# A change to a kernel

A Trainium2 kernel in raw Bass. Each change is traced through the code before it is run; then its result is given, and at the end why.

## The inputs

From the reference program:

~~~python
D_MODEL = 1024
BATCH = 1
SEQ = 256
DEPTH = 2
N_EVEN = (DEPTH + 1) // 2
N_ODD = DEPTH // 2
DN_ALPHA = (2.0 * DEPTH) ** 0.25
DN_BETA = (8.0 * DEPTH) ** -0.25
LN_EPS = 1e-5
NEG = -1e30
Q_BLOCK = 128
GM_WIDTH = D_MODEL // 2
GM_GROUPS = 4
GM_GROUP_DIM = GM_WIDTH // GM_GROUPS
GM_CHUNK = 128
MLA_HEADS = 8
MLA_NOPE = 64
MLA_ROPE = 32
MLA_V = 64
MLA_Q_RANK = D_MODEL // 4
MLA_KV_RANK = D_MODEL // 8
ROPE_BASE = 10000.0
AB_IN = 2 * GM_WIDTH + MLA_Q_RANK + MLA_KV_RANK + MLA_ROPE
AB_MIX = GM_WIDTH + MLA_HEADS * MLA_V
AB_SPLITS = (GM_WIDTH, 2 * GM_WIDTH, 2 * GM_WIDTH + MLA_Q_RANK,
             2 * GM_WIDTH + MLA_Q_RANK + MLA_KV_RANK)
NSA_HEADS = 16
NSA_GROUPS = 2
NSA_HPG = NSA_HEADS // NSA_GROUPS
NSA_DH = 64
NSA_CMP_LEN = 32
NSA_CMP_STRIDE = 16
NSA_CMP_HIDDEN = 256
NSA_SEL_LEN = 64
NSA_TOPK = 8
NSA_SEL_QBLOCK = 64
NSA_WINDOW = 512
NSA_BRANCHES = 3
NSA_KV = NSA_GROUPS * NSA_DH
C_MIX = NSA_HEADS * NSA_DH
NSA_FORCE = 1e4
MOE_GROUPS = 4
def setup_inputs(seed=0):
    out = dict(first_inputs(seed))
    for name, value in second_inputs(seed + 1).items():
        if name != "x":
            out[name + "_2"] = value
    return out
def setup_inputs(seed=0):
    import zlib
    import numpy as np
    out = dict(_drawn_inputs(seed))
    spreads = {}
    factors = {'ab_gm_ln_b': 7.038,
     'ab_mla_q_norm': 5.566,
     'ab_mla_kv_norm': 3.625,
     'c_cmp_pos': 3.972,
     'c_gate_b': 5.108,
     'moe_b_rg': 5.027,
     'moe_b_re': 5.488,
     'norm_mix_2': 7.652,
     'norm_ffn_2': 3.483,
     'attn_q_norm_2': 8.0,
     'attn_k_norm_2': 8.0,
     'moe_b_rg_2': 7.678,
     'moe_b_re_2': 6.547,
     'final_norm_2': 2.834}
    for name, (base, spread) in spreads.items():
        noise = np.random.default_rng([zlib.crc32(name.encode()), seed]).standard_normal(out[name].shape)
        drawn = base * np.exp(spread * noise) if base else spread * noise
        out[name] = __import__('jax').numpy.asarray(drawn.astype(out[name].dtype))
    for name, factor in factors.items():
        out[name] = (out[name] * factor).astype(out[name].dtype)
    return out
~~~

## The kernel

This version passes the check below. Parts that the changes do not touch are left out, as marked.

~~~python
from contextlib import ExitStack
import numpy as np
import concourse.bass as bass
from concourse import mybir
F32 = mybir.dt.float32
I32 = mybir.dt.int32
ALU = mybir.AluOpType
ACT = mybir.ActivationFunctionType
AX = mybir.AxisListType
P = 128
D = 1024
TOK = 256
TT = TOK // P
# ... lines 14 to 19 stand in the diff
NE = NG * EPG
CAP = 32
SIDE = P // CAP
ROUNDS = NE // SIDE
MAXPASS = TOK // CAP
START = 1
UNITS = 12
CREDIT = 4
XSLOTS = 2
RUN = 2048
FN1, FN2 = D // 4, D // 2
# ... lines 31 to 33 left out
class Phase:
    def __init__(self, kind, layer, fn=0):
        self.kind, self.layer, self.fn = kind, layer, fn
        self.slot0 = 0
        self.moe = 0
        self.xt = 0
        self.h = 0
        self.ln = 0
        self.rms = 0
    def slots(self):
        if self.kind == "moe":
            return ROUNDS * moe_slots(self.fn)
# ... lines 46 to 57 stand in the diff
        def sem(name):
            return ctx.enter_context(nc.semaphore(name))
        ring = sb("ring", [P, RING, SLOT])
        X = sb("X", [P, TT, D])
        XT = sb("XT", [P, KC, TOK])
# ... lines 63 to 65 left out
        mod = sb("mod", [P, 6 * D])
# ... lines 67 to 72 left out
        work = sb("work", [P, 11248])
# ... lines 74 to 78 left out
        before = sb("before", [P, P])
# ... lines 80 to 84 left out
        half = sb("half", [P, 64])
        extra_f = sb("extra_f", [P, 4])
        extra_i = sb("extra_i", [1, 4, 2], I32)
        acc = ctx.enter_context(nc.psum_tensor("acc", [P, TT, D], F32))
        pa = ctx.enter_context(nc.psum_tensor("pa", [P, 2, 512], F32))
        pb = ctx.enter_context(nc.psum_tensor("pb", [P, 2, 512], F32))
# ... lines 91 to 97 stand in the diff
        xt_ready = sem("xt_ready")
        vec = sem("vec_step")
# ... lines 100 to 112 left out
        S = {}
# ... lines 114 to 117 left out
        class Link:
            def __init__(self, eng, s):
                self.eng, self.s, self.n = eng, s, 0
            def __call__(self, ins):
# ... lines 122 to 134 stand in the diff
            def __init__(self, t):
                self.t, self.at = t, 0
            def take(self, *shape, rows=P):
                n = 1
                for s in shape:
                    n *= s
                v = self.t[0:rows, self.at:self.at + n]
                self.at += n
                assert self.at <= self.t.shape[1], (self.at, self.t.shape)
                if len(shape) == 1:
                    return v
                names = " ".join(f"d{i}" for i in range(len(shape)))
                return v.rearrange(f"p ({names}) -> p {names}", **{f"d{i}": s for i, s in enumerate(shape) if i})
# ... lines 148 to 153 left out
        def input_wait(eng, ph, t=TT - 1):
            if ph.h == 0:
                eng.wait_ge(x_loaded, 16)
                eng.wait_ge(consts, CONSTS)
            else:
                eng.wait_ge(h_ready, TT * (ph.h - 1) + t + 1)
        def transpose_tensor(pe, src, ph=None):
            for t in range(TT):
                if ph:
                    input_wait(pe, ph, t)
                dst = by_chunk((pa, pb)[t])
# ... lines 165 to 181 left out
        class Tally:
            def __init__(self):
                self.n = 0
# ... lines 185 to 188 left out
        def pow_pool(pool, cols, eps=None):
# ... lines 190 to 195 left out
            else:
                pool.sem_inc(eps_added, 1)
            nc.gpsimd.tensor_tensor(x, x, half[:, 0:cols.stop - cols.start], ALU.pow).then_inc(rstd_ready, 1)
# ... lines 199 to 205 left out
        def ln_vector(dve, ph, link, mixed=False):
            dve.wait_ge(ln_loaded, 32 * (ph.ln + 1))
            v = nc.vector
            for t in range(TT):
# ... lines 210 to 219 left out
                link(v.scalar_tensor_tensor(x, x, mv[:, 0:1], gain[:, :], ALU.subtract, ALU.mult))
                rstd_wait(dve)
# ... lines 222 to 228 stand in the diff
            nc.scalar.activation(to, x, ACT.Square, scale=float(D) ** -0.5, accum_out=stat[:, col:col + 1]).then_inc(squared, 1)
            act.wait_ge(squared, squares.next())
            act.sem_inc(ready, 1)
        def squares_scalar(act, first, to=junk):
# ... lines 233 to 235 left out
        def scale_vector(dve, ln, link, which):
            dve.wait_ge(ln_loaded, 32 * (ln + 1))
            link(nc.vector.scalar_tensor_tensor(shift[:, :], mod_of(which + 1), 1.0, gain[:, :], ALU.add, ALU.mult))
            dve.sem_inc(ln_used, 1)
        def modulate_vector(dve, link, which, t, h):
# ... lines 241 to 253 left out
            last.then_inc(h_ready, 1)
            dve.wait_ge(h_ready, h)
# ... lines 256 to 267 left out
        area = Area(work)
        m_xg = XT[:, :, 0:P]
# ... lines 270 to 272 left out
        m_silu = area.take(512)
        m_hh = area.take(512)
# ... lines 275 to 288 stand in the diff
        xfreed = sem("xslot_freed")
        by_run = sem("source_by_run")
# ... lines 291 to 295 left out
        def moe_names(ph):
            if ph.fn == FN1:
                return a["moe_w_gate"][ph.layer], a["moe_w_up"][ph.layer], a["moe_w_down"][ph.layer]
            return a["moe_w1_2"][ph.layer], a["moe_w3_2"][ph.layer], a["moe_w2_2"][ph.layer]
# ... lines 300 to 343 left out
        def router_vector(dve, ph, link):
# ... lines 345 to 358 left out
            v.tensor_tensor(m_g[1], lg, bc(gmax.unsqueeze(2), [P, TT, NG]), ALU.subtract).then_inc(rexp_in, 1)
# ... lines 360 to 383 left out
            link(v.tensor_reduce(extra_f[:, 2:3], pb[:, 1, 0:NE], AX.X, ALU.max))
            link(v.tensor_scalar(m_s[:, 8:12, :].rearrange("p a b -> p (a b)")[:, 0:MAXPASS - 1], thresh[:, :], extra_f[:, 2:3], None, ALU.is_lt))
            link(v.tensor_reduce(extra_f[:, 0:1], m_s[:, 8:12, :].rearrange("p a b -> p (a b)")[:, 0:MAXPASS - 1], AX.X, ALU.add))
# ... lines 387 to 400 stand in the diff
            n = moe_slots(ph.fn)
            n_down = ph.fn // P
            rows = SLOT // (2 * SIDE * ph.fn)
            for i in range(n):
                dst = slot_of(i)
                wait_free(i)
                if i < n - n_down:
                    for m, w in enumerate((gate, up)):
                        h = ph.fn // FN1
                        per = moe_slots(ph.fn) - n_down
                        src = w[ex].rearrange("j (h p c r) f -> h c p j (r f)", h=h, p=P, r=rows)[i * h // per, i % (per // h)]
                        sp.dma_start(dst[:, m * SLOT // 2:(m + 1) * SLOT // 2].rearrange("p (j f) -> p j f", j=SIDE), src).then_inc(fills(i), inc)
                else:
                    for m in range(2):
                        c = i - (n - n_down)
                        src = down[bass.ds(g * SIDE + m * 2, 2)].rearrange("j (h p c) f -> h c p j f", p=P, c=2)[c // 2, c % 2]
                        sp.dma_start(dst[:, m * SLOT // 2:(m + 1) * SLOT // 2].rearrange("p (j f) -> p j f", j=2), src).then_inc(fills(i), inc)
# ... lines 418 to 432 stand in the diff
                    s0 = 4 * half + 2 * m
                    for q in range(KC // 2):
                        k = half * KC // 2 + q
                        for j in range(SIDE):
                            if q == 0 and j % 2 == 0:
                                wait_full(s0 + j // 2)
                            at = j % 2 * RUN + q * fn
                            last = nc.tensor.matmul(hbank[m][j * CAP:(j + 1) * CAP, :], m_xg[:, k, j * CAP:(j + 1) * CAP],
                                                    slot_of(s0 + j // 2)[:, at:at + fn], start=(k == 0), stop=(k == KC - 1))
                    last.then_inc(free[0], 2 * free[1])
        def whole_down_tensor(pe, ph, wait_full, free, slot_of):
            n_down = ph.fn // P
            n_up = moe_slots(ph.fn) - n_down
            for c in range(n_down):
                for h in range(2):
                    for j in range(SIDE):
# ... lines 449 to 451 left out
                        at = j % 2 * RUN + c % 2 * D + h * 512
                        last = nc.tensor.matmul(pa[j * CAP:(j + 1) * CAP, h, :], m_ht[:, c, j * CAP:(j + 1) * CAP],
                                                slot_of(i)[:, at:at + 512], start=(c == 0), stop=(c == n_down - 1))
                if c % 2:
                    last.then_inc(free[0], 2 * free[1])
        def round_tensor(pe, ph, r, t, wait_full, free, slot_of, whole=False):
            fn = ph.fn
            rows = SLOT // (2 * SIDE * fn)
            n_down = fn // P
            n_up = moe_slots(fn) - n_down
            xg_ps = pa[:, :, :].rearrange("p a (k c) -> p (a k) c", c=P)
            hbank = (pb[:, 0, 0:fn], pb[:, 1, 0:fn])
# ... lines 464 to 478 left out
            pe.wait_ge(r["xg_copied"], 2 * (t + 1) + START)
            if whole:
                whole_up_tensor(pe, ph, wait_full, free, slot_of, hbank)
            for c in range(0 if whole else n_up):
                wait_full(c)
                slot = slot_of(c).rearrange("p (m j r f) -> p m j r f", m=2, j=SIDE, r=rows)
                for q in range(rows):
                    k = c * rows + q
                    for m in range(2):
                        for j in range(SIDE):
                            last = nc.tensor.matmul(hbank[m][j * CAP:(j + 1) * CAP, :], m_xg[:, k, j * CAP:(j + 1) * CAP],
                                                    slot[:, m, j, q, :], start=(k == 0), stop=(k == KC - 1))
                last.then_inc(*free)
            pe.wait_ge(r["hh_ready"], t + 1 + START)
            for c in range(n_down):
                hh = m_hh[:, c // 2 * FN1:(c // 2 + 1) * FN1].rearrange("p (f c) -> p f c", c=2)[:, :, c % 2]
                last = nc.tensor.transpose(pb[:, 0, c * P:(c + 1) * P], hh, ident[:, :])
            last.then_inc(r["ht_ps"], 1)
            pe.wait_ge(r["ht_copied"], t + 1 + START)
            if whole:
                whole_down_tensor(pe, ph, wait_full, free, slot_of)
            for c in range(0 if whole else n_down):
                wait_full(n_up + c)
                slot = slot_of(n_up + c).rearrange("p (j f) -> p j f", j=SIDE)
                for h in range(2):
                    for j in range(SIDE):
                        last = nc.tensor.matmul(pa[j * CAP:(j + 1) * CAP, h, :], m_ht[:, c, j * CAP:(j + 1) * CAP],
                                                slot[:, j, h * 512:(h + 1) * 512], start=(c == 0), stop=(c == n_down - 1))
                last.then_inc(*free)
            pe.wait_ge(r["y_copied"], 2 * (t + 1) + START)
            for tt in range(TT):
                for h in range(2):
# ... lines 511 to 525 stand in the diff
            shape = [P, TT, SIDE, CAP]
            dve.wait_ge(r["rank_next"], t + START)
            dve.wait_ge(r["gathered"], t + START)
            one = m_p.rearrange("p t (j s) -> p t j s", j=SIDE)
            gated = m_pw.rearrange("p t (j s) -> p t j s", j=SIDE)
            v.tensor_tensor(one, bc(iota[:, :].unsqueeze(1).unsqueeze(1), shape),
                            bc(m_rank[:, :, ex].unsqueeze(3), shape), ALU.is_equal).then_inc(r["p_ready"], 1)
            dve.wait_ge(r["p_ready"], t + 1 + START)
            dve.wait_ge(r["pwt_ps"], t + START)
            v.tensor_tensor(gated, one, bc(m_w[:, :, ex].unsqueeze(3), shape), ALU.mult).then_inc(r["pw_ready"], 1)
            v.tensor_scalar(m_rank[:, :, ex], m_rank[:, :, ex], float(CAP), None, ALU.subtract).then_inc(r["rank_next"], 1)
            dve.wait_ge(r["gathered"], t + 1 + START)
            v.tensor_copy(m_xg[:, 4:8, :], pa[:, 1, :].rearrange("p (k c) -> p k c", c=P)).then_inc(r["xg_copied"], 1)
# ... lines 539 to 544 stand in the diff
            freed_all(dve)
# ... lines 546 to 577 stand in the diff
            unit = UNITS // n
            with pe.If(more > 0):
                pe.wait_ge(R[0]["y_copied"], 2 * ROUNDS * (ph.moe + 1) + START)
                with pe.Fori(0, more) as ps:
                    with pe.Fori(0, ROUNDS) as g:
# ... lines 583 to 594 stand in the diff
                eng.wait_ge(R[0]["added"], ROUNDS * (ph.moe + 1) + START)
            eng.wait_ge(extra_ready, ph.moe + 1)
            more = eng.value_load(extra_i[0:1, ph.moe, 0:1], min_val=0, max_val=MAXPASS - 1)
            base = eng.value_load(extra_i[0:1, ph.moe, 1:2], min_val=0, max_val=4 * (MAXPASS - 1))
            unit = UNITS // n
            with eng.If(more > 0):
                eng.wait_ge(R[0]["added"], ROUNDS * (ph.moe + 1) + START)
                eng.wait_ge(R[0]["rank_next"], ROUNDS * (ph.moe + 1) + START)
                with eng.Fori(0, more) as ps:
# ... lines 604 to 609 stand in the diff
                eng.wait_ge(R[1]["added"], (base + more) * ROUNDS + START)
        def tables_pool(pool, link):
# ... lines 612 to 614 left out
            g.memset(half[:, :], -0.5).then_inc(consts, 1)
# ... lines 616 to 630 left out
        MODC = 6 * D // 512
        CTXC = 2 * D // 512
        area = Area(work)
        area.at = 8208
# ... lines 635 to 639 left out
        part_copied, row_ps, row_copied, sel_ready = sem("part_copied"), sem("row_ps"), sem("row_copied"), sem("selectors_ready")
        work_free = sem("work_free")
        bias_loaded = sem("bias_loaded")
        rows_moved = [sem(f"rows_moved{i}") for i in range(2)]
        def rows_count(layer, n):
            done = 0
            for l in range(layer + 1):
                for m in range(n % 2, MODC if l < layer else n + 1, 2):
                    done += 32 if l == 0 and m < CTXC else 16
            return done
        def d_part(n, early):
            return work[:, 5120 + n % 2 * 512:5632 + n % 2 * 512] if n >= early else XT[:, 2 * (n % 2):2 * (n % 2) + 2, :].rearrange("p k c -> p (k c)")
        def w_mod_sync(sp, ph, layer):
# ... lines 653 to 659 stand in the diff
            nc.vector.memset(d_cond, 0.0).then_inc(cond_ready, 1)
# ... lines 661 to 669 left out
        def block_tensor(pe, ph, layer, n, early):
            if n == 0:
                pe.wait_ge(cond_silu, layer + 1)
            else:
# ... lines 674 to 680 stand in the diff
                    last = nc.tensor.matmul(d_bank[j * CAP:(j + 1) * CAP, :], d_cond[:, k, :], w[:, k, :], start=(r == 0), stop=(r == 1))
            last.then_inc(freed, 1)
        def block_scalar(act, ph, layer, n, early):
            act.wait_ge(freed, ph.slot_mod + n + 1)
            if n >= 2:
                act.wait_ge(rows_moved[n % 2], rows_count(layer, n - 2))
            nc.scalar.copy(d_part(n, early), d_bank).then_inc(part_copied, 1)
        def rows_pool(pool, layer, early):
            if layer:
                pool.wait_ge(row_ps, MODC + CTXC)
            pool.dma_start(mod_rows[64:64 + MODC, :], a["b_mod_2"][layer].rearrange("(n c) -> n c", c=512)).then_inc(bias_loaded, 16)
            for n in range(MODC):
                pool.wait_ge(part_copied, MODC * layer + n + 1)
                part = d_part(n, early)
                pool.dma_start(mod_rows[4 * n:4 * n + 4, :], part[0:P:CAP, :]).then_inc(rows_moved[n % 2], 16)
                if layer == 0 and n < CTXC:
                    pool.dma_start(mod_rows[48 + 4 * n:52 + 4 * n, :], part[1:P:CAP, :]).then_inc(rows_moved[n % 2], 16)
# ... lines 698 to 702 left out
        def mod_tensor(pe, ph):
            pe.wait_ge(bias_loaded, 16 * (ph.layer + 1))
            for n in (MODC - 2, MODC - 1):
                pe.wait_ge(rows_moved[n % 2], rows_count(ph.layer, n))
# ... lines 707 to 716 left out
        def mod_scalar(act, ph):
# ... lines 718 to 727 left out
            for i, n in enumerate(mod_blocks(ph)):
# ... lines 729 to 731 left out
                dst = mod[:, n * 512:(n + 1) * 512] if n < MODC else c_mod[:, (n - MODC) * 512:(n - MODC + 1) * 512]
                nc.scalar.copy(dst, mod_bank(i)).then_inc(row_copied, 1)
            if ph.layer == 0:
                squares_scalar(act, ph.x0 - TT, flat_xt)
        def weights_of(w, cols, kk, i):
# ... lines 737 to 743 stand in the diff
        area = Area(work)
        area.at = 6144
# ... lines 746 to 750 left out
        s_gated, s_out = sem("gated_inverse"), sem("heads_copied")
# ... lines 752 to 812 left out
        def att_vector(dve, ph, sp):
            n0, n = ph.att0, ph.natt
            v = nc.vector
            for i in range(n + 1):
# ... lines 817 to 831 left out
                if j >= 0:
# ... lines 833 to 836 left out
                    if sp["gate"]:
                        sums = sums.rearrange("p (t u) -> p t u", u=2)
                        v.tensor_tensor(sums, sums, sp["gate"](j), ALU.mult).then_inc(s_gated, 1)
                        dve.wait_ge(s_gated, j + 1)
                    for lo, k, width in sp["rows"]:
                        x = pair_rows(sp["e"][:, j % 2, :], lo, width)
                        last = v.tensor_tensor(x, x, bc(t_s[:, j % 2, k:k + 2].unsqueeze(2), [P, 2, width]), ALU.mult)
                    last.then_inc(s_norm, 1)
        def out_tensor(pe, ph, q0):
            pe.wait_ge(s_out, ph.out0 + ph.nout)
            for t in range(TT):
# ... lines 848 to 854 stand in the diff
                    if c == 3 and t == 1:
                        last.then_inc(freed, 1)
                if t == 0:
                    last.then_inc(mix_done, 1)
            last.then_inc(freed, 1)
            pe.wait_ge(freed, q0 + 2)
            pe.sem_inc(mix_done, 1)
        NH, HD, NKV = 16, 64, 4
        NKEY = 2 * TOK
        area = Area(work)
# ... lines 865 to 870 left out
        area.at = 8480
# ... lines 872 to 905 left out
        def gqa_tensor(pe, ph):
# ... lines 907 to 911 left out
            for k in range(KC):
# ... lines 913 to 919 stand in the diff
                    for h in range(2):
# ... lines 921 to 923 left out
                if k % 2:
                    last.then_inc(freed, 1)
# ... lines 926 to 928 left out
            pe.wait_ge(part_copied, MODC + G_EARLY)
# ... lines 930 to 962 left out
        def gqa_vector(dve, ph, link):
# ... lines 964 to 1025 left out
            own = keys[:, TT * NKV:, :]
# ... lines 1027 to 1035 left out
        area = Area(work)
# ... lines 1037 to 1104 left out
        GW = D // 2
        NGM = GW // P
        QR, KVR = D // 4, D // 8
        LAT = QR + KVR + ROPE
        AB_IN = 2 * GW + LAT
# ... lines 1110 to 1115 left out
        area = Area(work)
# ... lines 1117 to 1120 left out
        area.at = 8720
# ... lines 1122 to 1137 left out
        area = Area(work)
        area.at = 6144
# ... lines 1140 to 1182 left out
        def ab_tensor(pe, ph):
            transpose_tensor(pe, X, ph)
            pe.wait_ge(xt_ready, 2 * (ph.xt + 1))
            for k in range(KC):
# ... lines 1187 to 1193 stand in the diff
                                     start=(k == 0 and m % 2 == 0), stop=(k == KC - 1), skip_group_check=True)
                for t in range(TT):
                    lat = XT[:, k, t * P:(t + 1) * P]
                    nc.tensor.matmul(acc[:, t, 0:GW], lat, w[:, GW:2 * GW], **fl)
                    last = nc.tensor.matmul(acc[:, t, 512:512 + LAT], lat, w[:, 2 * GW:AB_IN], **fl)
                if k % 2:
                    last.then_inc(freed, 1)
# ... lines 1201 to 1230 left out
            for h in range(NM):
                for t in range(TT):
                    at = (h % 4) * TOK + t * P
                    nc.tensor.transpose(acc[0:HQ, h // 4, at:at + P], b_q[:, t, h, :], ident[:, :])
                    at = (h % 2) * TOK + t * P
# ... lines 1236 to 1272 left out
        def ab_vector(dve, ph, link):
# ... lines 1274 to 1297 left out
            junk = b_rot
# ... lines 1299 to 1361 left out
        SH, SG, SD = 16, 2, 64
        CL, CS = 32, 16
        NB = TOK // CS - CL // CS + 1
        HID = 256
        SQ = SH * SD
        C_IN = SQ + 6 * SG * SD + 3 * SH
        CC = CL * SD // P
# ... lines 1369 to 1374 left out
        area = Area(work)
# ... lines 1376 to 1398 left out
        def nsa_spec(extra=None):
# ... lines 1400 to 1406 left out
            def values(i, weights):
                pair, br = i // 2, i % 2
                g = 2 * pair // (SH // SG)
                dst = [acc[u * SD:(u + 1) * SD, 0, 0:TOK] for u in range(2)]
# ... lines 1411 to 1418 left out
            return dict(CAUSAL, scores=scores, values=values, masked=True, per_pair=2, extra=extra, out=XT,
                        pt=work[:, 9200:11248].rearrange("p (a c) -> p a c", a=2),
                        gate=lambda i: n_gate[:, :, (i % 2 + 1) * SH + i // 2 * 2:(i % 2 + 1) * SH + i // 2 * 2 + 2])
# ... lines 1422 to 1427 left out
        def nsa_pool(pool, ph):
            pool.wait_ge(phase_done, ph.i)
            for dst, src in ((n_w2[:, 0, :, :], a["c_w_ck2"][0].rearrange("(c p) n -> p c n", p=P)),
                             (n_w2[:, 1, :, :], a["c_w_cv2"][0].rearrange("(c p) n -> p c n", p=P)),
                             (n_pos, a["cmp_pos_cols"]), (n_gb, a["c_gate_b"][0].partition_broadcast(P))):
                pool.dma_start(dst, src).then_inc(small, 16)
            for dst, src in ((raw[:, :], a["cond"]), (early[:, :], a["norm_mix_2"][0].partition_broadcast(P)),
# ... lines 1435 to 1437 left out
                pool.dma_start(dst, src).then_inc(small, 16)
# ... lines 1439 to 1450 left out
            tile_pows(pool, None)
        def nsa_tensor(pe, ph):
# ... lines 1453 to 1459 stand in the diff
                w = w_of(k)
                end = dict(stop=(k == KC - 1), skip_group_check=True)
# ... lines 1462 to 1478 left out
            for k in range(KC):
                w = w_of(k)
                for t in range(TT):
                    last = nc.tensor.matmul(pa[:, t, 0:VW], XT[:, k, t * P:(t + 1) * P], w[:, C_IN - VW:C_IN], start=(k == 0), stop=(k == KC - 1))
                if k % 2:
                    last.then_inc(freed, 1)
# ... lines 1485 to 1491 stand in the diff
            pe.wait_ge(n_hcp, 1)
            for i in range(2):
# ... lines 1494 to 1553 left out
        def nsa_vector(dve, ph, link):
# ... lines 1555 to 1560 left out
            for i in range(2):
                for g in range(SG):
                    seen = pb[:, i, g * TOK:(g + 1) * TOK]
                    src = bass.AP(seen.tensor, seen.offset, [list(seen.ap[0]), [2, CC], [CS, NB]])
# ... lines 1565 to 1595 left out
            dve.sem_inc(n_pr, 1)
# ... lines 1597 to 1602 left out
        last_ph = plan[-1]
# ... lines 1604 to 1612 stand in the diff
                if ph.kind != "mod":
                    dict(ab=ab_sync, nsa=nsa_sync, gqa=gqa_sync, fourier=fourier_sync, moe=moe_sync)[ph.kind](sp, ph)
            for t in range(TT):
                if final:
                    sp.wait_ge(result_ready, t + 1)
                else:
                    sp.wait_ge(phase_done, len(plan))
# ... lines 1620 to 1622 left out
        def _(pool):
            tables_pool(pool, Link(pool, poo))
            for ph in plan:
                if ph.kind == "moe":
# ... lines 1627 to 1635 left out
                    tile_pows(pool, None if ph.fn == FN1 else RMS_EPS, context_pow if before_gqa else None)
                elif ph.kind != "mod":
                    dict(ab=ab_pool, nsa=nsa_pool, gqa=gqa_pool, fourier=fourier_pool)[ph.kind](pool, ph)
            if final:
                gain_pool(pool, last_ph.ln + 1, a["final_norm_2"])
# ... lines 1641 to 1648 stand in the diff
                    pe.sem_inc(s, START)
            for ph in plan:
# ... lines 1651 to 1656 left out
        def _(act):
            for ph in plan:
                if ph.kind == "moe":
                    if ph.fn == FN2:
                        squares_scalar(act, ph.x0 - TT)
                    if ph.fn == FN1:
                        by_run_scalar(act, ph, 0)
                    transpose_scalar(act, ph.xt, XT)
# ... lines 1665 to 1671 stand in the diff
                squares_scalar(act, last_ph.x0)
        @block.vector
        def _(dve):
# ... lines 1675 to 1678 left out
            for ph in plan:
# ... lines 1680 to 1686 stand in the diff
                        ln_vector(dve, ph, link)
# ... lines 1688 to 1690 left out
                elif ph.kind != "mod":
                    dict(ab=ab_vector, nsa=nsa_vector, gqa=gqa_vector, fourier=fourier_vector)[ph.kind](dve, ph, link)
                dve.sem_inc(phase_done, 1)
                if ph.i + 1 < len(plan) and ph.fn == FN1 and plan[ph.i + 1].kind == "mod":
                    dve.sem_inc(x_ready, TT)
            if final:
                dve.wait_ge(ln_loaded, 32 * (last_ph.ln + 2))
                for t in range(TT):
                    rstd_wait(dve)
# ... lines 1700 to 1706 stand in the diff
        ph.i = i
        block1 = kind in ("ab", "nsa") or fn == FN1
        if not block1 and kind != "mod":
            h += 1
        ph.narrow = sum(q.fn == FN1 for q in plan)
        ph.slot0, ph.moe, ph.xt, ph.h, ph.ln, ph.att0, ph.out0, ph.masked0 = slot, moe, xt, h, ln, att, out_, masked
        ph.natt = {"ab": 4, "nsa": 16, "gqa": 16}.get(kind, 0)
        ph.slot_mod = slot + {"nsa": 6, "gqa": 4}.get(kind, 0)
        ph.rows0 = rows
        rows += {0: 16, 1: 12}[layer] if kind == "mod" else 0
        ph.nout = {"ab": 5, "nsa": 8, "gqa": 8, "fourier": 2}.get(kind, 0)
        small += 16 * {"ab": 0, "nsa": 9, "moe": 0, "gqa": 0, "fourier": 0, "mod": 0}[kind]
        ph.small = small
# ... lines 1720 to 1726 left out
        ph.lnh = h
        h += block1
        ph.mix = mix
# ... lines 1730 to 1732 left out
        ph.x0 = x
# ... lines 1734 to 1781 left out
~~~

## The check

Each version is built for the chip and then run in the instruction-level simulator with its race detector on. The run must end, and the outputs must be finite and agree with the reference within bounds. A version can fail by a data race, a semaphore race, a deadlock, NaN or inf, wrong values, a read of memory that it has not written, or a refusal by the build. The simulator fills memory that was never written with NaN and refuses most reads of bytes that still belong to an earlier tile. The race detector takes semaphore waits and drains, with what follows from them, as order. Queue order serves between TensorE's matmuls and transposes, except in the row-tile case below; on another engine it does not order a compute instruction's write after an earlier compute instruction's read, whatever the distance. It also counts as data races, when nothing orders them, two engines on one PSUM bank and 32-partition quadrant, reads included; two matmuls from different row tiles of one tiling mode into one bank and quadrant; and two Pool instructions in which different Q7 cores both read or both write the same 16 partitions, the cores being counted from each operand's start partition. A wait on an engine's compute instruction covers its earlier compute instructions. Most reads of SBUF or PSUM bytes last written under another tensor's name are refused, padding included.

## Change 1, to the kernel above

~~~diff
--- before.py
+++ after.py
@@ -14,6 +14,7 @@
 KC = D // P
 NEG = -1e30
 RING = 6
+DEEP = 9
 SLOT = 4096
 FILL = 32
 NG, EPG = 4, 8
@@ -46,12 +47,35 @@
         return {"ab": 6, "nsa": 20, "mod": 0, "gqa": 18, "fourier": 2}[self.kind]
 def run_parts(fn, i):
     if fn == FN1:
-        return [(0, i, 0), (1, i, 0)] if i < SIDE else [(2, 2 * (i - SIDE), 0), (2, 2 * (i - SIDE) + 1, 0)]
+        return [(i // 2, 2 * (i % 2), 0), (i // 2, 2 * (i % 2) + 1, 0)]
     half, w, pair = (i // 4, i // 2 % 2, i % 2) if i < 8 else ((i - 8) // 2, 2, i % 2)
     return [(w, 2 * pair, half), (w, 2 * pair + 1, half)]
+class Place:
+    def __init__(self, slot, use, after):
+        self.slot, self.use, self.after = slot, use, after
+def ring_places(plan):
+    places = []
+    last = {}
+    uses = [0] * DEEP
+    for ph in plan:
+        if ph.kind == "moe":
+            own = sorted(range(RING), key=lambda i: last.get(i, -1))
+            lent = list(range(RING, DEEP))
+            order = own[:4] + lent + own[4:] if ph.fn == FN1 else own[:4] + lent[:2] + own[4:] + lent[2:]
+            for i in lent:
+                last.pop(i, None)
+        else:
+            order = sorted(range(RING), key=lambda i: last.get(i, -1))
+        for n in range(ph.slots()):
+            i = order[n % len(order)]
+            uses[i] += 1
+            places.append(Place(i, uses[i], last.get(i)))
+            last[i] = len(places) - 1
+    return places
 def moe_slots(fn):
     return (2 * D * fn * SIDE + fn * D * SIDE) // (P * SLOT)
 def build_model(nc, a, out, plan):
+    at = ring_places(plan)
     with ExitStack() as ctx:
         def sb(name, shape, dt=F32):
             return ctx.enter_context(nc.sbuf_tensor(name, shape, dt))
@@ -91,7 +115,7 @@
         x_loaded = sem("x_loaded")
         select_loaded = sem("select_loaded")
         consts = sem("consts")
-        full = [sem(f"slot{i}_full") for i in range(RING)]
+        full = [sem(f"slot{i}_full") for i in range(DEEP)]
         freed = sem("slot_freed")
         h_ready = sem("h_ready")
         xt_ps = sem("xt_ps")
@@ -122,13 +146,18 @@
                 self.n += 1
                 ins.then_inc(self.s, 1)
                 self.eng.wait_ge(self.s, self.n)
+        def slot(q):
+            i = at[q].slot
+            return ring[:, i, :] if i < RING else lent[i - RING]
         def slot_wait(eng, q):
-            eng.wait_ge(full[q % RING], FILL * (q // RING + 1))
+            eng.wait_ge(full[at[q].slot], FILL * at[q].use)
+        def slot_free(sp, q):
+            if at[q].after is not None:
+                sp.wait_ge(freed, at[q].after + 1)
         def slot_fill(sp, q, parts):
-            if q >= RING:
-                sp.wait_ge(freed, q - RING + 1)
+            slot_free(sp, q)
             for dst, src in parts:
-                sp.dma_start(dst, src).then_inc(full[q % RING], 16)
+                sp.dma_start(dst, src).then_inc(full[at[q].slot], 16)
         def bc(v, shape):
             return v.to_broadcast(shape)
         class Area:
@@ -222,7 +251,7 @@
                 v.scalar_tensor_tensor(x, x, stat[:, 32 + t:33 + t], shift[:, :], ALU.mult, ALU.add).then_inc(h_ready, 1)
                 dve.wait_ge(h_ready, TT * ph.lnh + t + 1)
             dve.sem_inc(ln_used, 1)
-        junk = work[:, 9200:9200 + D]
+        junk = work[:, 0:D]
         def mod_of(i):
             return mod[:, i * D:(i + 1) * D]
         def square_scalar(act, x, col, to=junk, ready=var_ready):
@@ -275,14 +304,14 @@
         m_ht = area.take(4, P)
         m_yg = XT[:, :, P:TOK]
         m_log = area.take(TT, 4 + NE)
-        m_lt = work[0:NG + NE, 9200 + D:9200 + D + TOK]
+        m_lt = m_silu[0:NG + NE, 0:TOK]
         m_rank = area.take(TT, NE)
         m_w = area.take(TT, NE)
         m_a = area.take(TT, NE)
         m_t = [area.take(TT, NE) for _ in range(4)]
         m_g = [area.take(TT, NG) for _ in range(3)]
         m_s = area.take(16, TT)
-        xring = area.take(XSLOTS, SLOT)
+        lent = [area.take(SLOT), area.take(SLOT), mod[:, 0:SLOT]]
         R = [{n: sem(f"{n}{k}") for n in (
             "p_ready", "pw_ready", "rank_next", "gathered", "xg_copied", "pwt_ps", "pwt_copied", "silu_done", "hh_ready", "ht_ps", "ht_copied", "y_copied", "added")} for k in ("", "_x")]
         xfull = [sem(f"xslot{i}_full") for i in range(XSLOTS)]
@@ -387,14 +416,23 @@
             link(v.tensor_copy(extra_i[0:1, ph.moe, :], extra_f[0:1, 0:2]))
             link(v.tensor_tensor(extra_f[:, 1:2], extra_f[:, 1:2], extra_f[:, 0:1], ALU.add))
             dve.sem_inc(extra_ready, 1)
-        def whole_sync(sp, ph, g, wait_free, fills, slot_of):
-            gate, up, down = moe_names(ph)
+        def whole_sync(sp, ph, g):
+            names = moe_names(ph)
             for i in range(moe_slots(ph.fn)):
-                dst = slot_of(i)
-                wait_free(i)
+                q = ph.slot0 + g * moe_slots(ph.fn) + i
+                if at[q].after is None and at[q].slot >= RING:
+                    lent_wait(sp, ph, at[q].slot)
+                parts = []
                 for m, (w, j, half) in enumerate(run_parts(ph.fn, i)):
-                    src = (gate, up, down)[w][bass.ds(g * SIDE + j, 1)].rearrange("j (h p r) f -> h p j (r f)", h=ph.fn // FN1, p=P)[half]
-                    sp.dma_start(dst[:, m * RUN:(m + 1) * RUN].rearrange("p (j f) -> p j f", j=1), src).then_inc(fills(i), FILL // 2)
+                    src = names[w][g * SIDE + j].rearrange("(h p r) f -> h p (r f)", h=ph.fn // FN1, p=P)[half]
+                    parts.append((slot(q)[:, m * RUN:(m + 1) * RUN], src))
+                slot_fill(sp, q, parts)
+        def lent_wait(sp, ph, i):
+            mixer = plan[ph.i - 1]
+            if i == DEEP - 1 and ph.fn == FN2:
+                sp.wait_ge(h_ready, TT * ph.h)
+            else:
+                sp.wait_ge(s_out, mixer.out0 + mixer.nout)
         def round_sync(sp, ph, g, wait_free, fills, slot_of, inc):
             gate, up, down = moe_names(ph)
             ex = bass.ds(g * SIDE, SIDE)
@@ -418,15 +456,15 @@
         def whole_up_tensor(pe, ph, wait_full, free, slot_of, hbank):
             fn = ph.fn
             if fn == FN1:
-                for k in range(KC):
-                    for m in range(2):
+                for m in range(2):
+                    for k in range(KC):
                         for j in range(SIDE):
-                            if k == 0 and m == 0:
-                                wait_full(j)
-                            w = slot_of(j)[:, (m * KC + k) * fn:(m * KC + k + 1) * fn]
-                            last = nc.tensor.matmul(hbank[m][j * CAP:(j + 1) * CAP, :], m_xg[:, k, j * CAP:(j + 1) * CAP], w,
-                                                    start=(k == 0), stop=(k == KC - 1))
-                last.then_inc(free[0], SIDE * free[1])
+                            if k == 0 and j % 2 == 0:
+                                wait_full(2 * m + j // 2)
+                            at = j % 2 * RUN + k * fn
+                            last = nc.tensor.matmul(hbank[m][j * CAP:(j + 1) * CAP, :], m_xg[:, k, j * CAP:(j + 1) * CAP],
+                                                    slot_of(2 * m + j // 2)[:, at:at + fn], start=(k == 0), stop=(k == KC - 1))
+                    last.then_inc(free[0], 2 * free[1])
                 return
             for half in range(2):
                 for m in range(2):
@@ -511,15 +549,15 @@
                     last = nc.tensor.matmul(acc[:, tt, h * 512:(h + 1) * 512], m_pwt[:, tt * P:(tt + 1) * P],
                                             m_yg[:, 4 * h:4 * h + 4, :], start=False, stop=True, skip_group_check=True)
             last.then_inc(r["added"], 1)
-        def round_scalar(act, ph, r, t, freed_up, freed_all):
+        def round_scalar(act, ph, r, t, freed_gate, freed_all):
             fn = ph.fn
             act.wait_ge(r["gathered"], t + 1 + START)
             nc.scalar.copy(m_xg[:, 0:4, :], pa[:, 0, :].rearrange("p (k c) -> p k c", c=P)).then_inc(r["xg_copied"], 1)
-            freed_up(act)
+            freed_gate(act)
             nc.scalar.activation(m_silu[:, 0:fn], pb[:, 0, 0:fn], ACT.Silu).then_inc(r["silu_done"], 1)
             freed_all(act)
             nc.scalar.copy(m_yg[:, 0:4, :], pa[:, 0, :].rearrange("p (k c) -> p k c", c=P)).then_inc(r["y_copied"], 1)
-        def round_vector(dve, ph, r, t, g, freed_all):
+        def round_vector(dve, ph, r, t, g, freed_up, freed_all):
             fn = ph.fn
             v = nc.vector
             ex = bass.ds(g * SIDE, SIDE)
@@ -539,6 +577,7 @@
             dve.wait_ge(r["pwt_ps"], t + 1 + START)
             v.tensor_copy(m_pwt, pb[:, 1, 0:TOK]).then_inc(r["pwt_copied"], 1)
             dve.wait_ge(r["silu_done"], t + 1 + START)
+            freed_up(dve)
             v.tensor_tensor(m_hh[:, 0:fn], m_silu[:, 0:fn], pb[:, 1, 0:fn], ALU.mult).then_inc(r["hh_ready"], 1)
             dve.wait_ge(r["ht_ps"], t + 1 + START)
             v.tensor_copy(m_ht[:, 0:fn // P, :], pb[:, 0, 0:fn].rearrange("p (c s) -> p c s", s=P)).then_inc(r["ht_copied"], 1)
@@ -546,32 +585,29 @@
             v.tensor_copy(m_yg[:, 4:8, :], pa[:, 1, :].rearrange("p (k c) -> p k c", c=P)).then_inc(r["y_copied"], 1)
         def moe_sync(sp, ph):
             n = moe_slots(ph.fn)
-            with sp.Fori(0, ROUNDS) as g:
-                def wait_free(i):
-                    sp.wait_ge(freed, ph.slot0 + g * n + i - RING + 1)
-                whole_sync(sp, ph, g, wait_free, lambda i: full[(ph.slot0 + i) % RING],
-                           lambda i: ring[:, (ph.slot0 + i) % RING, :])
+            for g in range(ROUNDS):
+                whole_sync(sp, ph, g)
             sp.wait_ge(extra_ready, ph.moe + 1)
             more = sp.value_load(extra_i[0:1, ph.moe, 0:1], min_val=0, max_val=MAXPASS - 1)
             base = sp.value_load(extra_i[0:1, ph.moe, 1:2], min_val=0, max_val=4 * (MAXPASS - 1))
             unit = UNITS // n
             with sp.If(more > 0):
+                sp.wait_ge(freed, ph.slot0 + ROUNDS * n)
                 with sp.Fori(0, more) as ps:
                     with sp.Fori(0, ROUNDS) as g:
                         t = (base + ps) * ROUNDS + g
                         def wait_free(i):
                             sp.wait_ge(xfreed, t * UNITS + (CREDIT + unit * (i + 1 - XSLOTS)))
                         round_sync(sp, ph, g, wait_free, lambda i: xfull[i % XSLOTS],
-                                   lambda i: xring[:, i % XSLOTS, :], 16 * unit)
+                                   lambda i: ring[:, i % XSLOTS, :], 16 * unit)
+                sp.wait_ge(xfreed, (base + more) * (ROUNDS * UNITS) + CREDIT)
         def moe_tensor(pe, ph):
             n = moe_slots(ph.fn)
             router_tensor(pe, ph)
-            with pe.Fori(0, ROUNDS) as g:
-                def wait_full(i):
-                    q = ph.slot0 + i
-                    pe.wait_ge(full[q % RING], g * (FILL * (n // RING)) + FILL * (q // RING + 1))
-                round_tensor(pe, ph, R[0], g + ROUNDS * ph.moe, wait_full, (freed, 1),
-                             lambda i: ring[:, (ph.slot0 + i) % RING, :], whole=True)
+            for g in range(ROUNDS):
+                q = ph.slot0 + g * n
+                round_tensor(pe, ph, R[0], g + ROUNDS * ph.moe, lambda i: slot_wait(pe, q + i), (freed, 1),
+                             lambda i: slot(q + i), whole=True)
             pe.wait_ge(extra_ready, ph.moe + 1)
             more = pe.value_load(extra_i[0:1, ph.moe, 0:1], min_val=0, max_val=MAXPASS - 1)
             base = pe.value_load(extra_i[0:1, ph.moe, 1:2], min_val=0, max_val=4 * (MAXPASS - 1))
@@ -583,12 +619,13 @@
                         t = (base + ps) * ROUNDS + g
                         def wait_full(i):
                             pe.wait_ge(xfull[i % XSLOTS], t * (FILL * UNITS // XSLOTS) + 32 * unit * (i // XSLOTS + 1))
-                        round_tensor(pe, ph, R[1], t, wait_full, (xfreed, unit), lambda i: xring[:, i % XSLOTS, :])
+                        round_tensor(pe, ph, R[1], t, wait_full, (xfreed, unit), lambda i: ring[:, i % XSLOTS, :])
         def moe_other(eng, ph, body, last=False):
             n = moe_slots(ph.fn)
             up = n - ph.fn // P
-            with eng.Fori(0, ROUNDS) as g:
+            for g in range(ROUNDS):
                 body(R[0], g + ROUNDS * ph.moe, g,
+                     lambda e: e.wait_ge(freed, ph.slot0 + g * n + up - 2),
                      lambda e: e.wait_ge(freed, ph.slot0 + g * n + up),
                      lambda e: e.wait_ge(freed, ph.slot0 + g * n + n))
             if last:
@@ -604,6 +641,7 @@
                     with eng.Fori(0, ROUNDS) as g:
                         t = (base + ps) * ROUNDS + g
                         body(R[1], t, g,
+                             lambda e: e.wait_ge(xfreed, t * UNITS + (CREDIT + unit * up)),
                              lambda e: e.wait_ge(xfreed, t * UNITS + (CREDIT + unit * up)),
                              lambda e: e.wait_ge(xfreed, t * UNITS + (CREDIT + UNITS)))
             if last:
@@ -653,7 +691,7 @@
             w = a["w_mod_2"][layer]
             for n in range(MODC):
                 q = ph.slot_mod + n
-                dst = ring[:, q % RING, :].rearrange("p (k c) -> p k c", k=KC)
+                dst = slot(q).rearrange("p (k c) -> p k c", k=KC)
                 src = w[:, n * 512:(n + 1) * 512].rearrange("(k p) c -> p k c", p=P)
                 slot_fill(sp, q, [(dst[:, 0:4, :], src[:, 0:4, :]), (dst[:, 4:8, :], src[:, 4:8, :])])
         def cond_vector(dve, layer):
@@ -674,7 +712,7 @@
                 pe.wait_ge(part_copied, MODC * layer + n)
             q = ph.slot_mod + n
             slot_wait(pe, q)
-            w = ring[:, q % RING, :].rearrange("p (k c) -> p k c", k=KC)
+            w = slot(q).rearrange("p (k c) -> p k c", k=KC)
             for r in range(2):
                 for j in range(SIDE):
                     k = SIDE * r + j
@@ -737,7 +775,7 @@
             return w[i * kk * P:(i + 1) * kk * P, cols].rearrange("(k p) c -> p k c", p=P)
         def stream_sync(sp, w, q0, n, kk, width):
             for i in range(n):
-                dst = ring[:, (q0 + i) % RING, 0:kk * width].rearrange("p (k c) -> p k c", k=kk)
+                dst = slot(q0 + i)[:, 0:kk * width].rearrange("p (k c) -> p k c", k=kk)
                 src = weights_of(w, slice(0, width), kk, i)
                 h = kk // 2
                 slot_fill(sp, q0 + i, [(dst[:, 0:h, :], src[:, 0:h, :]), (dst[:, h:kk, :], src[:, h:kk, :])])
@@ -848,7 +886,7 @@
                 for c in range(KC):
                     if t == 0 and c % 4 == 0:
                         slot_wait(pe, q0 + c // 4)
-                    w = ring[:, (q0 + c // 4) % RING, :].rearrange("p (k c) -> p k c", k=4)[:, c % 4, :]
+                    w = slot(q0 + c // 4).rearrange("p (k c) -> p k c", k=4)[:, c % 4, :]
                     for h in range(2):
                         last = nc.tensor.matmul(acc[:, t, h * 512:(h + 1) * 512], XT[:, c, t * P:(t + 1) * P], w[:, h * 512:(h + 1) * 512],
                                                 start=(c == 0), stop=(c == KC - 1))
@@ -913,7 +951,7 @@
                 q = ph.slot0 + k // 2
                 if k % 2 == 0:
                     slot_wait(pe, q)
-                w = ring[:, q % RING, 0:3072].rearrange("p (k c) -> p k c", k=2)[:, k % 2, :]
+                w = slot(q)[:, 0:3072].rearrange("p (k c) -> p k c", k=2)[:, k % 2, :]
                 for t in range(TT):
                     fl = dict(start=(k == 0), stop=(k == KC - 1))
                     lat = XT[:, k, t * P:(t + 1) * P]
@@ -1187,7 +1225,7 @@
                 q = ph.slot0 + k // 2
                 if k % 2 == 0:
                     slot_wait(pe, q)
-                w = ring[:, q % RING, 0:2 * AB_IN].rearrange("p (k c) -> p k c", k=2)[:, k % 2, :]
+                w = slot(q)[:, 0:2 * AB_IN].rearrange("p (k c) -> p k c", k=2)[:, k % 2, :]
                 fl = dict(start=(k == 0), stop=(k == KC - 1), skip_group_check=True)
                 for m in range(NGM):
                     nc.tensor.matmul(pa[:, m // 2, (m % 2) * TOK:(m % 2 + 1) * TOK], w[:, m * P:(m + 1) * P], XT[:, k, :],
@@ -1453,7 +1491,7 @@
             transpose_tensor(pe, X, ph)
             pe.wait_ge(xt_ready, 2 * (ph.xt + 1))
             def w_of(k):
-                return ring[:, (ph.slot0 + k // 2) % RING, 0:2 * C_IN].rearrange("p (k c) -> p k c", k=2)[:, k % 2, :]
+                return slot(ph.slot0 + k // 2)[:, 0:2 * C_IN].rearrange("p (k c) -> p k c", k=2)[:, k % 2, :]
             for k in range(KC):
                 if k % 2 == 0:
                     slot_wait(pe, ph.slot0 + k // 2)
@@ -1485,7 +1523,7 @@
             pe.wait_ge(n_ftr, 1)
             for i in range(2):
                 slot_wait(pe, ph.slot0 + 4 + i)
-                w = ring[:, (ph.slot0 + 4 + i) % RING, :].rearrange("p (c n) -> p c n", c=CC)
+                w = slot(ph.slot0 + 4 + i).rearrange("p (c n) -> p c n", c=CC)
                 for c in range(CC):
                     last = nc.tensor.matmul(pb[0:SG * NB, i, 0:HID], n_ft[:, i, c, :], w[:, c, :], start=(c == 0), stop=(c == CC - 1))
                 last.then_inc(freed, 1)
@@ -1604,9 +1642,6 @@
         final = last_ph.kind not in ("ab", "nsa") and last_ph.fn != FN1
         @block.sync
         def _(sp):
-            if plan[0].kind == "moe":
-                for s in full:
-                    sp.sem_inc(s, FILL)
             sp.dma_start(X[:, :, :], a["x"].rearrange("(t p) d -> p t d", p=P)).then_inc(x_loaded, 16)
             sp.dma_start(select[:, :], a["mod_select"]).then_inc(select_loaded, 16)
             for ph in plan:
@@ -1641,8 +1676,6 @@
                 tile_pows(pool, RMS_EPS)
         @block.tensor
         def _(pe):
-            if plan[0].kind == "moe":
-                pe.sem_inc(freed, RING)
             pe.sem_inc(xfreed, CREDIT)
             for r in R:
                 for s in r.values():
@@ -1665,7 +1698,7 @@
                     if ph.fn == FN1:
                         by_run_scalar(act, ph, 1)
                     router_scalar(act, ph)
-                    moe_other(act, ph, lambda r, t, g, up, every: round_scalar(act, ph, r, t, up, every))
+                    moe_other(act, ph, lambda r, t, g, gate, up, every: round_scalar(act, ph, r, t, gate, every))
                 else:
                     dict(ab=ab_scalar, nsa=nsa_scalar, mod=mod_scalar, gqa=gqa_scalar, fourier=fourier_scalar)[ph.kind](act, ph)
             if final:
@@ -1680,7 +1713,7 @@
                 if ph.kind == "moe":
                     transpose_vector(dve, ph.xt, XT)
                     router_vector(dve, ph, link)
-                    moe_other(dve, ph, lambda r, t, g, up, every: round_vector(dve, ph, r, t, g, every), last=True)
+                    moe_other(dve, ph, lambda r, t, g, gate, up, every: round_vector(dve, ph, r, t, g, up, every), last=True)
                     if ph.i + 1 < len(plan) and plan[ph.i + 1].kind == "mod":
                         dve.sem_inc(work_free, 1)
                     if ph.fn == FN1:
@@ -1700,7 +1733,7 @@
                     nc.vector.scalar_tensor_tensor(X[:, t, :], X[:, t, :], stat[:, 32 + t:33 + t], gain[:, :], ALU.mult, ALU.mult).then_inc(result_ready, 1)
 def make_plan(kinds):
     plan = []
-    slot = RING if kinds[0][0] == "moe" else 0
+    slot = 0
     moe = xt = h = ln = small = att = out_ = masked = rows = mix = x = 0
     for i, (kind, layer, fn) in enumerate(kinds):
         ph = Phase(kind, layer, fn)
~~~

### Trace

1. The hunks, in order.
 - `DEEP = 9`; `run_parts` for FN1 now gives two experts of one matrix per slot; `ring_places` fixes a slot, use count and predecessor for every fill outside the extra passes.
 - `full` grows to 9 semaphores; `slot`, `slot_wait`, `slot_free` and `slot_fill` index through `at`.
 - `junk` moves from work[9200:10224] to work[0:1024]; `m_lt` moves into `m_silu`; `xring` becomes `lent`: two areas of `work` and `mod[:, 0:4096]`.
 - `whole_sync` is unrolled and gains `lent_wait` on `s_out` or `h_ready`.
 - `whole_up_tensor` for FN1 puts m outermost; `round_scalar` waits for `up - 2`; `round_vector` waits for `up`.
 - Extra passes stream through ring slots 0 and 1 with two new SP waits.
 - Mixer and modulation weights use `slot(q)`; the starting credits on `full` and `freed` go; `make_plan` starts at slot 0.

2. Numbering. Does `at[q]` agree with the order of `freed` increments? Phases contribute `ph.slots()` places and `slot` starts at 0, so q is the place index. The threshold is `after + 1`, the count once that place has been released. FN1 has moe_slots = (2*1024*256*4 + 256*1024*4)/(128*4096) = 6, FN2 has 12. FN1 releases 2 per m and 2 after odd c: 2, 4, 6. FN2 releases 2, 4, 6, 8, then 10, 12. The removed credits match the removed offset `- RING`, and a first fill of a ring slot has `after` None, so nothing waits for an absent credit.

3. FN1 contents. Slots 0 and 1 hold gates of experts 0,1 and 2,3; slots 2 and 3 the up matrices; slots 4 and 5 the down ones. The matmul waits for `2 * m + j // 2` and reads `j % 2 * RUN + k * fn`; k = 7 ends at 2048 = RUN. The source `"(h p r) f -> h p (r f)"` gives r = 8 and 8*256 = 2048 columns, and for the down matrix 2*1024 = 2048. Two DMAs add 16 each, so the full 32 is awaited per use, and the next fill follows the release.

4. Early gate read. ACT reads pb bank 0 at `up - 2`. For FN1 up = 4, count 2: the m = 0 group is complete. For FN2 up = 8, count 6: half 0 m 0, half 0 m 1, half 1 m 0 are done, so bank 0 is final. PE then writes pb bank 1, another bank. DVE reads the up product in bank 1 only after `freed_up(dve)`. The extra pass passes the `up` lambda for both, also safe. m_silu's previous reader, DVE, fed `hh_ready`, which PE awaited before this round's releases; ordered.

5. Extra passes on ring slots 0 and 1. SP waits for `ph.slot0 + ROUNDS * n`, all ordinary reads of this phase. First wait: t = 0, i = 0, unit = 2 gives 4 + 2*(−1) = 2, met by CREDIT 4. The closing `xfreed` wait of (base + more)*96 + 4 lets no later fill reach slots 0 and 1 before the extra reads. Separate `xfull` semaphores keep `full` counts intact.

6. `lent[2]` on `mod`. Does FN2 overwrite a shift still needed? The slot covers mod_of(0) to mod_of(3). The wait for `h_ready` at TT * ph.h stands behind the modulation's last instruction; scale and gate parts 4 and 5 lie at 4096 and above. The later `mod_scalar` copies follow PE's row products, issued after the expert matmuls, and a wait on PE covers those. Closed by `sp.wait_ge(h_ready, TT * ph.h)`. For FN1, where a left-out line keeps the by-run source is not shown.

7. `junk` and `m_lt`. work[0:1024] overlaps the round buffers, but the FN2 squares run on X after the mixer's residual and before the rounds; `act.wait_ge(squared, ...)` separates repeats. `m_lt` is router scratch used before `m_silu` in the rounds. Other callers of `junk` are left out.

8. `lent[0]` and `lent[1]` on `work`. With the left-out takes at about 768 columns, the buffers before them sum to 768 + 3*512 + 72 + 192 + 256 + 24 + 32 = 2880, so the lent slots cover roughly work[2880:11072], within 11248. Who else reads that range late? `d_part` gives work[5120:6144] for n >= early. `rows_pool` reads it by DMA: `pool.dma_start(mod_rows[4 * n:4 * n + 4, :], part[0:P:CAP, :]).then_inc(rows_moved[n % 2], 16)`. In gqa, `pe.wait_ge(part_copied, MODC + G_EARLY)` suggests that only the first blocks use XT, so the last blocks, n = 10 and 11, use work[5120:6144].

9. What awaits those two DMAs? `block_scalar` for n waits for `rows_count(layer, n - 2)`; the last, n = 11, covers n = 9. The counts for n = 10 and 11 are awaited by `mod_tensor`, in the `mod` phase after the expert phase. The new fill of `lent[0]` is issued in the expert phase after `sp.wait_ge(s_out, mixer.out0 + mixer.nout)` alone. `s_out` follows the head copies, which no printed line ties to `rows_moved`. The Trainium skill on DMA engines says that the ordering a kernel author has is the completion semaphore, so Pool having issued the DMA proves nothing.

10. Did the earlier version have the same overlap? `xring` lay there, but it was written only in extra passes, after `extra_ready`, far later in the order. The new write comes in the first round: position 4 in the FN1 and FN2 orders is slot 6, `lent[0]`. Lines 698 to 702 and the attention scalars are left out and could hold a wait; a Pool wait there would still have to reach SP through `s_out`.

11. Deadlock check. SP's waits on `s_out` and `h_ready` come after the mixer's output weights are issued, so the mixer can finish. The lent slots were popped from `last`, and their earlier PE reads precede the next mixer's `s_out`. No cycle appears.

12. Forecast. Arithmetic, slot numbering and the gate split close. The weak place is the fill of `lent[0]` over work[5120:6144], ordered by `s_out` but not by the last `rows_moved`. If no left-out wait intervenes, the detector will report a DMA write against an unordered DMA read. A data race is the most likely failure, with a pass about as plausible because the deciding lines are partly unseen.

Verdict before the run: it fails with a data race (chance of passing: 48 in 100).

### Result

The version failed with a data race.

~~~text
RaceCondition: Single-core race (core 0)
WRITE(work) without proper synchronization with prior op READ(work) that updates rows_moved1 to 128, but this WRITE only waited on rows_moved1 >= 112. Both are SDMA packets (numbered per (queue, engine) ring, over the whole run, in the order their producers registered them): prior is packets on SWDGE queue 0 (qPoolDynamic) engines 12,13,14,15 (#37 on engine 0); current is packets on HWDGE queue of SP (qSPDynamicHW) engines 0,1,2,3,4,5,6,7,8,9,10,11,12,13,14,15 (#159 on engine 0): different DMA queues, and nothing but a waited semaphore orders packets across queues. Remedy: wait the earlier DMA [cut]
Prior Instruction I-1729 :  PL DMACopy wait:S[part_copied]>=12 out=[dt.float32@mod_rows_set+22528:[[512, 4], [1, 512]]] in=[dt.float32@work_set+5632:[[359936, 4], [1, 512]]] queue=qPoolDynamic mode=Copy oob_is_err=True cce_op=AluOpType.bypass single_packet=False ant_dge_precooked=False  update:S[rows_moved1]+=16
Current Instruction I-395 :  SP DMACopy out=[dt.float32@work_set+4928:[[11248, 128], [1, 2048]]] in=[dt.float32@in_moe_w_down_set+8650752:[[2048, 128], [1, 2048]]] queue=qSPDynamicHW mode=Copy oob_is_err=True cce_op=AluOpType.bypass single_packet=False ant_dge_precooked=True  update:S[slot6_full]+=16
~~~

## Trying a fix

Step 9 found it: prior I-1729, `part_copied` >= 12, is block 11's Pool read at work+5632. Current I-395 fills `slot6_full` from work+4928 knowing only `rows_moved1` >= 112; `rows_count(0, 11)` is 128. Block 10 and likely gqa's counts need the same wait.

~~~diff
--- before.py
+++ after.py
@@ -434,4 +434,8 @@
             else:
                 sp.wait_ge(s_out, mixer.out0 + mixer.nout)
+                if mixer.kind in ("nsa", "gqa"):
+                    layer = 1 if mixer.kind == "gqa" else 0
+                    for n in (MODC - 2, MODC - 1):
+                        sp.wait_ge(rows_moved[n % 2], rows_count(layer, n))
         def round_sync(sp, ph, g, wait_free, fills, slot_of, inc):
             gate, up, down = moe_names(ph)
~~~

SP now waits for both full counts, 128 and 128 after nsa, 224 and 208 or less swapped by parity after gqa as `rows_count` gives them, before writing `lent`. Pool issues those DMAs once ACT has copied the parts, likely within the mixer, so no cycle should form. The risk is a second race hidden by this one: left-out readers of the upper part of `work` or of `mod` may still be unordered against slots 7 and 8. Chance of passing: 64 in 100.

The patched version passed the check.

The run confirms, in the simulator and not on a chip, that both counts close the race. The patch cures the fault; it gives up only starting slot 6's fill, and SP's later fills, before the last two row copies finish. The block 10 and gqa waits, the latter resting on left-out lines, were not tested alone. The "224 and 208 or less" written before this run is false: `rows_count(1, 10)` and `rows_count(1, 11)` are both 224.

## Why change 1 failed

The rule is in the message and the Trainium skill's page on DMA engines: a waited completion semaphore orders DMAs on different queues, and the order of issue does not.

The nearest wait is the one `block_scalar` makes for the block two before. For n = 11 it is `rows_count(0, 9)`, the 112 of the message: it covers block 9 and not block 11. That it reaches SP through `s_out` is likely.

A chip is exposed too: weights could land before Pool's DMA has read the row, giving wrong modulation. Before the change, `xring` covered these bytes but was filled only under `sp.If(more > 0)`, after `extra_ready`.

The trace in hindsight. The forecast was right, for the right cause. Step 9 decided it. One side remark is false: step 7 says that the other callers of `junk` are left out, but `squares_scalar(act, last_ph.x0)` is printed and writes `junk` by default; nothing in the result turns on it.

Step 8 named gqa as the example; the reported case is the FN1 expert phase after nsa, where the blocks belong to modulation layer 0. Its 768 for left-out takes was a guess, and 2880 + 2048 = 4928 confirms it. Step 10's doubt about left-out lines 698 to 702 and the attention scalars is settled: no wait there that reaches this fill covers n = 11. The read for n = 10, on `rows_moved0`, was likely unordered as well; no run shows it alone. Steps 6 and 7 also leaned on left-out lines; the patched version's pass settles them for the simulator only.

To carry over. When scratch space is lent to a new DMA destination, list every instruction and DMA that may still use those bytes. Check that the completion of each, for a DMA on another queue as a rule its full count, reaches the issuing queue, directly or through other waits, before the first fill that overlaps them. Only within one ring does a later packet's write follow an earlier packet's read without a wait.
